# A change to a kernel

A Trainium2 kernel in raw Bass. Each change is traced through the code before it is run; then its result is given, and at the end why.

## The inputs

From the reference program:

~~~python
D_MODEL = 1024
BATCH = 1
SEQ = 512
DEPTH = 2
N_MIXERS = 2
N_META = 16
EXPAND = 2
E_POOL = EXPAND * D_MODEL
POOL_WINDOWS = (2, 4, 8, 16)
N_POOL_GROUPS = len(POOL_WINDOWS)
POOL_GROUP_DIM = E_POOL // N_POOL_GROUPS
E_HGRN = EXPAND * D_MODEL
HGRN_HEAD_DIM = 128
N_HGRN_HEADS = E_HGRN // HGRN_HEAD_DIM
CHUNK = 64
PAD_FRONT = (-N_META) % CHUNK
N_POOL_LAYERS = (DEPTH + 1) // 2
N_HGRN_LAYERS = DEPTH // 2
EPS = 1e-6
N_Q_HEADS = 8
N_KV_HEADS = 2
HEAD_DIM = 64
ATTN_WIDTH = N_Q_HEADS * HEAD_DIM
KV_WIDTH = N_KV_HEADS * HEAD_DIM
WINDOW = 128
ATTN_BLOCK = 128
GMLP_GROUPS = 4
GMLP_GROUP_DIM = 128
GMLP_WIDTH = GMLP_GROUPS * GMLP_GROUP_DIM
CHUNK_2 = 128
SPLITS = (ATTN_WIDTH, KV_WIDTH, KV_WIDTH, ATTN_WIDTH,
          GMLP_WIDTH, GMLP_WIDTH, GMLP_WIDTH, D_MODEL, D_MODEL)
IN_WIDTH = sum(SPLITS)
ALPHA = (2 * DEPTH) ** 0.25
BETA = (8 * DEPTH) ** -0.25
LN_EPS = 1e-5
_drawn_inputs = setup_inputs
def setup_inputs(seed=0):
    out = dict(first_inputs(seed))
    for name, value in second_inputs(seed + 1).items():
        if name != "x":
            out[name + "_2"] = value
    return out
def setup_inputs(seed=0):
    import zlib
    import numpy as np
    out = dict(_drawn_inputs(seed))
    spreads = {}
    factors = {'b_in_2': 8.0,
     'attn_sinks_2': 200.0,
     'gmlp_ln_g_2': 53.878,
     'gmlp_ln_b_2': 50.789,
     'w_spatial_2': 3.029,
     'b_spatial_2': 53.983,
     'b_out_2': 2.807,
     'w_branch_attn_2': 4.01}
    for name, (base, spread) in spreads.items():
        noise = np.random.default_rng([zlib.crc32(name.encode()), seed]).standard_normal(out[name].shape)
        drawn = base * np.exp(spread * noise) if base else spread * noise
        out[name] = __import__('jax').numpy.asarray(drawn.astype(out[name].dtype))
    for name, factor in factors.items():
        out[name] = (out[name] * factor).astype(out[name].dtype)
    return out
~~~

## The kernel

This version passes the check below. Parts that the changes do not touch are left out, as marked.

~~~python
from contextlib import ExitStack
import concourse.bass as bass
from concourse import mybir
F32 = mybir.dt.float32
F32R = mybir.dt.float32r
I32 = mybir.dt.int32
ALU = mybir.AluOpType
ACT = mybir.ActivationFunctionType
AX_X = mybir.AxisListType.X
P = 128
D = 1024
KT = D // P
META = 16
SEQ = 512
# ... lines 15 to 21 left out
CH = SEQ // P
# ... lines 23 to 90 left out
def program(nc, a, out):
    with ExitStack() as ctx:
        def sb(name, shape, dt=F32, where=ctx):
            return where.enter_context(nc.sbuf_tensor(name, shape, dt))
        def sem(name):
            return ctx.enter_context(nc.semaphore(name))
        acc = [ctx.enter_context(nc.psum_tensor(f"acc{s}", [P, 2, 512], F32)) for s in range(2)]
        aux = ctx.enter_context(nc.psum_tensor("aux", [P, 2, 512], F32))
        aux2 = ctx.enter_context(nc.psum_tensor("aux2", [P, 2, 512], F32))
# ... lines 100 to 116 left out
        ident = sb("ident", [P, P])
# ... lines 118 to 121 left out
        sq = [sqs[:, s, :] for s in range(2)]
        rstd = sb("rstd", [P, T])
        xns = sb("xns", [P, 2, T])
        xn = [xns[:, s, :] for s in range(2)]
# ... lines 126 to 151 left out
        with ExitStack() as in_b:
            fb, kb, gb = [], [], []
            q_second = sb("q_second", [P, 3, SEQ], where=in_b)
            for p in range(2):
                if p:
                    q_first = sb("q_first", [P, 3, SEQ], where=in_b)
                for bufs, name, w in ((fb, "fb", T), (kb, "kb", T), (gb, "gb", SEQ)):
# ... lines 159 to 163 left out
                    bufs.append([sb(f"{name}{p}{x}", [P, w], where=in_b) for x in range(2)])
# ... lines 165 to 179 left out
            kt = [sq[x][:, 0:SEQ - P].rearrange("p (c d) -> p c d", c=CH - 1) for x in range(2)]
            ktm = [sb(f"ktm{x}", [P, P], where=in_b) for x in range(2)]
            st = [sb(f"st{x}", [P, CH, P], where=in_b) for x in range(2)]
            og = [sq[x][:, 0:SEQ] for x in range(2)]
# ... lines 184 to 195 left out
        nd = sb("nd", [P, 2 * P], where=in_c)
# ... lines 197 to 205 left out
        sb("y_place", [P, PAD_C], where=in_c)
        with ExitStack() as before_g:
            ws = sb("ws", [P, 4, P], where=before_g)
# ... lines 209 to 215 stand in the diff
            qs_a = sb("qs_a", [P, 4, SEQ], F32R, where=made_from)
            za = sb("za", [P, 4, SEQ], where=made_from)
            ug = sb("ug", [P, 4, SEQ], where=made_from)
            zg = sb("zg", [P, 4, SEQ], where=made_from)
        yah = sb("yah", [P, 4, SEQ], F32R, where=in_c)
        yal = sb("yal", [P, 4, SEQ], F32R, where=in_c)
        ygh = sb("ygh", [P, 4, SEQ], F32R, where=in_c)
        ygl = sb("ygl", [P, 4, SEQ], F32R, where=in_c)
        with ExitStack() as before_m:
            kf = sb("kf", [P, SEQ], where=before_m)
            vf = sb("vf", [P, SEQ], where=before_m)
# ... lines 227 to 238 stand in the diff
        junk = sqs[:, :, :].rearrange("p s t -> p (s t)")[:, 0:D]
        def tokens_only(x):
            return x[:, :, :].rearrange("p k t -> p (k t)")[:, META:META + KT * SEQ].rearrange("p (k t) -> p k t", k=KT)
# ... lines 242 to 253 left out
        c_landed, mask_landed = sem("c_landed"), sem("mask_landed")
# ... lines 255 to 277 left out
        lc_landed, ws_full, ws_ready = sem("lc_landed"), sem("ws_full"), sem("ws_ready")
        sigc_ready = sem("sigc_ready")
        qs_high, qs_low = sem("qs_high"), sem("qs_low")
        kc_high, kc_low = sem("kc_high"), sem("kc_low")
        vn_step = sem("vn_step")
# ... lines 283 to 289 stand in the diff
        mix_full, yg_step = sem("mix_full"), sem("yg_step")
        yghi_ready, yglo_ready = sem("yghi_ready"), sem("yglo_ready")
        m_ready, mhi_ready, mlo_ready = sem("m_ready"), sem("mhi_ready"), sem("mlo_ready")
# ... lines 293 to 298 left out
        x_ready, xt_full, xthi_ready, xtlo_ready = (sem("x_ready"), sem("xt_full"), sem("xthi_ready"),
                                                    sem("xtlo_ready"))
        gb_landed, out_sent = sem("gb_landed"), sem("out_sent")
        passed = {"sp": sem("passed_sp"), "pool": sem("passed_pool"), "dve": sem("passed_dve")}
        def wait_apart(eng, name, *waits):
            for s, v in waits:
                eng.wait_ge(s, v)
            eng.sem_inc(passed[name], 1)
# ... lines 307 to 314 left out
        def split_hi(act, kind, m, landed, freed):
            act.wait_ge(raw_landed[(m // 2) % RAW], landed)
            if freed is not None:
                act.wait_ge(lin_done, freed)
            act.activation(piece(whi, kind, m), raw_view(kind, m), ACT.Copy).then_inc(hi_ready, 1)
        def split_lo(dve, kind, m, before):
            dve.wait_ge(hi_ready, before + m + 1)
            dve.tensor_tensor(piece(wlo, kind, m), raw_view(kind, m), piece(whi, kind, m),
                              ALU.subtract).then_inc(lo_ready, 1)
        def products(pe, dst, stat, mov, first, last):
            pe.matmul(dst, stat[0], mov[0], start=first, stop=False)
            pe.matmul(dst, stat[0], mov[1], start=False, stop=False)
            return pe.matmul(dst, stat[1], mov[0], start=False, stop=last)
        def unit(pe, slot, kind, m, half, K, rhs, tokens, k_wait=None, mid=None, late=None):
            hi, lo = piece(whi, kind, m), piece(wlo, kind, m)
            cols = slice(128 * half, 128 * half + 128)
            parts = [(0, 0 if rhs is of_xc else META, SEQ)] if tokens == SEQ else [(0, 0, TH), (1, TH, TH)]
            for n, (bank, t0, w) in enumerate(parts):
                for k in range(K):
                    if n == 0 and k_wait is not None:
# ... lines 335 to 337 left out
                    if mid is not None and k == K // 2 - 1 and tokens == SEQ:
                        mid()
                    if late is not None and n == 1 and k == K // 2 - 1:
                        late()
                if mid is not None and n == 0 and tokens == T:
# ... lines 343 to 350 left out
        def weighted_hi(act, v, k, wcol):
            act.activation(xhi[:, k, :], h[:, k, :], ACT.Copy, scale=vec1[:, wcol + k:wcol + k + 1])\
               .then_inc(xhi_ready, 1)
        def weighted_lo(dve, v, k, wcol):
            dve.wait_ge(xhi_ready, 8 * v + k + 1)
            dve.scalar_tensor_tensor(out=xlo[:, k, :], in0=h[:, k, :], scalar=vec1[:, wcol + k:wcol + k + 1],
                                     in1=xhi[:, k, :], op0=ALU.mult, op1=ALU.subtract).then_inc(xlo_ready, 1)
# ... lines 358 to 367 left out
        def x_turned(k):
            return (aux, aux2)[k % 4 // 2][:, k % 2, :]
# ... lines 370 to 421 left out
        def first_products(pe, par, x):
            l0 = first_at(par, x)
            both = qall[x][:, l0:l0 + 2, :]
            for c, n in [(c, n) for c in range(CH) for n in range(4)]:
                rows = slice(32 * n, 32 * n + 32)
# ... lines 427 to 430 left out
        def level_products(pe, level, par, x):
# ... lines 432 to 437 left out
            for c, n in [(c, n) for c in range(CH) for n in range(4)] if level <= MASKED else []:
                rows = slice(32 * n, 32 * n + 32)
# ... lines 440 to 516 left out
        def b_vector_step(dve, s, pair, par, z=(zhib, zlob)):
            def scores_read(level, x):
# ... lines 519 to 532 left out
                elif level > MASKED:
                    for n in range(64 // m):
                        rows = slice(2 * m * n, 2 * m * n + m)
# ... lines 536 to 576 left out
            elif s == S_KV:
                for x in range(2):
# ... lines 579 to 583 left out
                    dve.tensor_copy(st[x][:, 0, :], aux2[:, x, 0:P]).then_inc(st_ready, 1)
# ... lines 585 to 596 left out
            elif s == S_ON:
                for x in range(2):
# ... lines 599 to 604 left out
                    if par:
                        done = dve.scalar_tensor_tensor(out=og[x][:, :], in0=aux2[:, x, :], scalar=weight,
                                                        in1=gb[par][x][:, :], op0=ALU.mult, op1=ALU.mult)
                    for q in range(0 if par else 4):
                        rows = turned_rows[:, SEQ * x + P * q:SEQ * x + P * q + P].rearrange("p (c i) -> p c i", c=CH)
                        done = dve.scalar_tensor_tensor(out=by_chunks(og[x][:, :])[:, :, q, :], in0=rows, scalar=weight,
# ... lines 611 to 613 left out
                for x in range(2):
                    dve.wait_ge(zbhi_ready, 2 * pair + x + 1)
                    at = 2 * par + x
                    dve.tensor_tensor(z[1][:, at, :], og[x][:, :], z[0][:, at, :], ALU.subtract)\
                       .then_inc(zblo_ready, 1)
        def outputs_blocks(dve, pair):
            for x in range(2):
                dve.wait_ge(on_ready, 1 + 2 * pair + x + 1)
                dve.transpose(st[x].rearrange("p c d -> p (c d)").rearrange("p (b c i) -> p c b i", b=4, c=CH),
                              by_chunks(xn[x][:, 0:SEQ])).then_inc(ot_blocks, 1)
        def b_scalar_step(act, s, pair, par, z=(zhib, zlob)):
            if 1 <= s < GROUPS:
                g = s - 1
                m = 2 ** (2 * g + 1)
                for x in range(2):
                    act.wait_ge(q_step, q_after(pair, 2 * g + 1, x))
                    act.activation(first_halves(q_of(2 * g + 3, par, x), m), first_halves(q_of(2 * g + 2, par, x), m),
                                   ACT.Copy).then_inc(q_copied, 1)
                lo = 0 if m < META else META
                for x in range(2):
                    act.wait_ge(k_step, k_after(pair, 2 * g + 1, x))
                    act.activation(second_halves(k_of(2 * g + 3, par, x)[:, lo:T], m),
                                   second_halves(k_of(2 * g + 2, par, x)[:, lo:T], m), ACT.Copy)\
                       .then_inc(k_copied, 1)
            elif s == S_KT:
                for x in range(2):
                    act.wait_ge(kt_full, 2 * pair + x + 1)
                    act.activation(kt[x][:, :, :], aux[:, x, 0:3 * P].rearrange("p (c d) -> p c d", c=3),
                                   ACT.Copy).then_inc(kt_ready, 1)
                    act.activation(ktm[x][0:META, :], aux[0:META, x, 3 * P:4 * P], ACT.Copy).then_inc(kt_ready, 1)
            elif s == S_O:
                for x in range(2):
                    act.wait_ge(o_full, 2 * pair + x + 1)
                    for c in range(CH):
                        done = act.activation(sq[x][:, P * c:P * c + P], aux[:, x, P * c:P * c + P],
# ... lines 649 to 653 left out
                for x in range(2):
                    for c in range(CH):
                        r = CH * x + c
                        done = act.activation(xn[x][:, P * c:P * c + P], aux[:, x, P * c:P * c + P], ACT.Copy,
                                              scale=om[:, 24 + r:25 + r])
                    done.then_inc(on_ready, 1)
            elif s == S_ON:
                for x in range(2):
                    act.wait_ge(zb_ready, 1 + 2 * pair + x + 1)
                    act.activation(z[0][:, 2 * par + x, :], og[x][:, :], ACT.Copy).then_inc(zbhi_ready, 1)
        def pair_units(i, part):
            if part == "first":
# ... lines 666 to 670 left out
        def pair_half(part, i):
            if part == "first":
                return UB // 2
            if part == "last":
                return U7 // 2
            return UB // 2 + (4 if part == "odd" else 8) + (B_STEPS // 2) * i
# ... lines 677 to 682 stand in the diff
        for entry in C_PLAN:
            stage, index, kind, m, half, u = entry
            if kind == "vg":
# ... lines 686 to 701 left out
        def c_slots():
            att = 0
            order = []
            for entry in C_PLAN:
                stage, index, kind, m, half, u = entry
# ... lines 707 to 718 stand in the diff
                        side.append(("mix", index))
                    order.append((entry, q, side))
            return order
# ... lines 722 to 744 left out
        def _(sp):
            def const(dst, src):
                sp.dma_start(dst, src).then_inc(const_landed, 16)
            def x_part(rows, cols, landed):
                sp.dma_start(xt[:, rows.start // P:rows.stop // P, cols],
                             a["x"][0][rows, cols].rearrange("(c p) n -> p c n", p=P)).then_inc(landed, 16)
# ... lines 751 to 754 left out
            sp.dma_start(ident[:, :], a["c_ident"]).then_inc(first_landed, 16)
# ... lines 756 to 837 left out
            for i in range(DEPTH):
# ... lines 839 to 855 left out
                for n, (kind, src) in enumerate(chunks):
                    N = C_PIECES // 2 * i + n
                    if n == len(chunks) - 2:
                        sp.wait_ge(yalo_ready, 4 * i + 4)
# ... lines 860 to 872 left out
        def _(pool):
# ... lines 874 to 877 left out
            for k in range(1, KT):
# ... lines 879 to 881 left out
                pool.tensor_tensor(xn[0], sq[0] if k == 1 else xn[0], sq[k % 2], ALU.add).then_inc(sq_summed, 1)
# ... lines 883 to 919 left out
            pool.dma_start(nd[:, :], a["c_nd"]).then_inc(c_landed, 16)
            pool.dma_start(causal[:, :], a["c_causal"]).then_inc(c_landed, 16)
# ... lines 922 to 925 left out
        def _(pe):
# ... lines 927 to 940 left out
            def first_rows():
                pe.wait_ge(first_landed, 32)
                pe.transpose(acc[0][:, 0, NW0:FNW], rows1[NW0:FNW, :], ident[NW0:FNW, NW0:FNW]).then_inc(vec_full, 1)
# ... lines 944 to 948 left out
            def vectors():
                pe.wait_ge(const_landed, 16 * 6)
                pe.wait_ge(rstd_first, 2)
                pe.transpose(aux2[:, 0, 0:N_V1], rows1[:, :], ident[0:N_V1, 0:N_V1]).then_inc(vec_full, 1)
                pe.transpose(aux2[:, 1, 0:N_V2], rows2[:, :], ident[0:N_V2, 0:N_V2]).then_inc(vec_full, 1)
# ... lines 954 to 1063 left out
            def b_pair(i, part, process):
                pair, u0, p0 = pair_units(i, part)
                slot = 0
                def side():
# ... lines 1068 to 1071 left out
                for j, (what, x) in enumerate(PAIR_UNITS):
                    pe.wait_ge(acc_done[x], pair_half(part, i) + j // 2)
                    pe.wait_ge(lo_ready, p0 + j + 1 + CREDIT)
                    first = part == "first" and j == 0
                    unit(pe, x, "k8", j, 0, KT, of_x, T if what in "fi" else SEQ,
                         (lambda k: pe.wait_ge(xlo_ready, KT + k + 1)) if first else None, side,
# ... lines 1078 to 1086 left out
            b_pair(None, "first", None)
# ... lines 1088 to 1096 left out
            def g2_part(c, j):
# ... lines 1098 to 1100 left out
                for n in range(4):
                    pe.matmul(dst[:, P * n:P * n + P], h[:, 4 * j + n, META + P * c:META + P * c + P],
                              ident[:, :], start=(n == 0), stop=False, is_transpose=True)
# ... lines 1104 to 1116 left out
            def g3_part(dst, c, j, tiles, first, last):
                for k in tiles:
# ... lines 1119 to 1123 left out
                    mm = products(pe, dst[:, j, :], (zh[:, P * c:P * c + P], zl[:, P * c:P * c + P]),
                                  (hi[:, k % 2, :], lo[:, k % 2, :]), first and k == tiles[0],
# ... lines 1126 to 1140 left out
            def turn(b, c):
                pe.wait_ge(x_ready, 4 * b + c + 1)
                pe.wait_ge(xtlo_ready, 4 * b + c)
                dst = aux2
                for k in range(KT):
                    mm = pe.transpose(dst[:, k // 4, P * (k % 4):P * (k % 4) + P],
                                      xr[:, c, P * k:P * k + P], ident[:, :])
# ... lines 1148 to 1160 left out
            for j in range(2):
                g3_part(acc[1], 3, j, (0, 1, 2, 3), True, True)
                if j == 0:
# ... lines 1164 to 1172 stand in the diff
                        for x in range(2):
# ... lines 1174 to 1187 stand in the diff
                    lo = 0 if b else P
                    keys = slice(P * (b - 1) + lo, P * (b + 1))
                    for x in range(2):
                        q = qs[2 * p + x][:, P * b:P * b + P]
# ... lines 1192 to 1207 stand in the diff
                    for c in range(CH):
                        mm = pe.transpose(aux2[:, 0, P * c:P * c + P], vf[:, P * c:P * c + P], ident[:, :])
                    mm.then_inc(vtc_full, 1)
                elif what == "ws":
                    pe.wait_ge(lc_landed, 96 * i + 96)
                    for g in range(4):
# ... lines 1214 to 1221 stand in the diff
                    pe.wait_ge(yg_step, 1 + 12 * i + max(3 * n - 2, 0))
                    for c in range(CH):
                        mm = pe.matmul(aux[:, 1, P * c:P * c + P], vn[:, c, P * n:P * n + P], wst[:, n, :],
# ... lines 1225 to 1271 left out
            def wo_second(i, c):
                if c >= 2:
                    pe.wait_ge(y1_ready, 4 * i + c - 1)
                if i == DEPTH - 1 and c == CH - 1:
                    for dst, cols in ((aux[:, 1, 0:LAST], slice(0, LAST)), (aux2[:, 0, 0:512 - LAST], slice(LAST, 512))):
# ... lines 1277 to 1300 left out
            for i in range(DEPTH):
# ... lines 1302 to 1306 left out
                for (stage, index, kind, m, half, u), q, side in C_ORDER:
# ... lines 1308 to 1323 left out
                    else:
                        k_wait = None
                        if stage in ("bra", "brg"):
                            y, ready = ((yah, yal), yalo_ready) if stage == "bra" else ((ygh, ygl), yglo_ready)
# ... lines 1328 to 1333 left out
                    for what, n in side:
                        side_tensor(i, what, n)
                wo_first(i)
                for c in range(CH):
# ... lines 1338 to 1344 stand in the diff
            act.dma_start(mt[:, :], a["meta_tokens"]).then_inc(meta_landed, 16)
            act.dma_start(raw[0][:, 0:512].rearrange("p (k n) -> p k n", n=256), w_in_a[:, 0:2, 0:256])\
               .then_inc(first_half, 16)
            act.dma_start(xt[:, 0:2, 2 * P:4 * P], a["x"][0][0:2 * P, 2 * P:4 * P].rearrange("(c p) n -> p c n", p=P))\
               .then_inc(x_landed[1], 16)
            def row_squares(half, tiles):
                cols = slice(4 * P * half, 4 * P * half + 4 * P)
                act.wait_ge(x_landed[2 * half + 1], 16 if half else 32)
                for c in tiles:
                    if half and c < 2:
                        act.wait_ge(sx_ready, c + 1)
                    place = xsq[:, c, :] if c < 2 else (xn if half else sq)[c - 2][:, 0:4 * P]
                    act.activation(place, xt[:, c, cols], ACT.Square, accum_out=ss[:, c, half:half + 1])\
                       .then_inc(sx_ready, 1)
            def x_high(k):
                act.wait_ge(xt_turned, k + 1)
                act.activation(xhi[:, k, META:T], x_turned(k), ACT.Copy,
                               scale=vec1[:, NW0 + k:NW0 + k + 1]).then_inc(xhi_ready, 1)
            def half_hi(m):
                act.activation(piece(whi, "k8", m)[:, 0:4, :], raw_view("k8", m)[:, 0:4, :], ACT.Copy)\
                   .then_inc(half_high, 1)
            def rest_hi(m):
                act.activation(piece(whi, "k8", m)[:, 4:KT, :], raw_view("k8", m)[:, 4:KT, :], ACT.Copy)\
# ... lines 1368 to 1374 left out
            act.activation(xhi[:, :, 0:META], meta_w, ACT.Copy).then_inc(meta_high, 1)
# ... lines 1376 to 1398 left out
            act.activation(rstd[:, META:T], aux2[:, 0, :], ACT.Copy).then_inc(rstd_first, 1)
            act.activation(rstd[:, 0:META], aux2[:, 1, 0:META], ACT.Copy).then_inc(rstd_first, 1)
# ... lines 1401 to 1407 left out
            def u_hi(G, n):
                act.wait_ge(win_step, 1 + WIN_AT[G] + (G + 3) * (n + 1))
                act.activation(uhi[:, n, :], pu[n % 2][:, :], ACT.Copy).then_inc(uhi_ready, 1)
            for i in range(A_ITERS):
                for u, (gg, stage, n, kind, m, half) in enumerate(A_PLAN):
# ... lines 1413 to 1422 left out
                    if stage == "grp":
                        act.wait_ge(acc_done[slot], UA // 2 + (A_UNITS // 2) * i + u // 2 + 1)
                        act.activation(zhia[:, n, :], pz[slot][:, :], ACT.Copy).then_inc(zahi_ready, 1)
# ... lines 1426 to 1430 left out
                    if stage == "out" and G == NG - 1:
# ... lines 1432 to 1435 left out
                        act.activation(sq[n % 2][:, :], h[:, n, :], ACT.Square).then_inc(sq_ready, 1)
# ... lines 1437 to 1439 left out
            def b_pair(i, part, process, after):
# ... lines 1441 to 1443 left out
                def side():
# ... lines 1445 to 1504 left out
            b_pair(None, "first", None, "k8")
# ... lines 1506 to 1513 left out
            def last_norm_scalar():
                pair = 2 * NG - 1
                for x in range(2):
                    act.wait_ge(o_full, 2 * pair + x + 1)
                    for c in range(CH):
                        done = act.activation(sq[x][:, P * c:P * c + P], aux[:, x, P * c:P * c + P],
# ... lines 1520 to 1525 left out
                for c in range(CH):
                    done = act.activation(xn[1][:, P * c:P * c + P], aux[:, 1, P * c:P * c + P], ACT.Copy,
                                          scale=om[:, 24 + CH + c:25 + CH + c])
                done.then_inc(on_second, 1)
            for s in range(STEPS):
# ... lines 1531 to 1534 left out
                if s in (1, 2):
                    c = 1 + s
                    act.wait_ge(ht_full, c - 1)
                    act.activation(xr[:, c, :].rearrange("p (j n) -> p j n", j=2), acc[c % 2][:, :, :],
                                   ACT.Copy).then_inc(acc_done[c % 2], 1)
# ... lines 1540 to 1551 left out
            def turned_hi(b, c):
                act.wait_ge(xt_full, 4 * b + c + 1)
                src = aux2
                act.activation(xch[:, :, P * c:P * c + P],
                               src[:, :, :].rearrange("p j (k t) -> p (j k) t", t=P), ACT.Copy)\
# ... lines 1557 to 1579 left out
            deviation(0, 3)
            c_split_hi(3)
            turned_hi(0, 2)
# ... lines 1583 to 1612 stand in the diff
                act.wait_ge(lin_done, c_base(i))
                act.dma_start(brow[:, :], a["b_out_2"][i:i + 1, :].to_broadcast([P, D])).then_inc(brow_landed, 16)
                def rows(dst, src):
                    act.dma_start(dst, src).then_inc(lc_landed, 16)
                def row(name, w):
                    return a[name][i:i + 1, :].to_broadcast([P, w])
                rows(ws[:, :, :], a["w_spatial_2"].rearrange("l g t s -> t (l g) s")[:, 4 * i:4 * i + 4, :])
                rows(bvg[:, :], a["b_in_2"][i:i + 1, P * COL2["vg"]:P * COL2["vg"] + 512]
                     .to_broadcast([P, 512]))
                rows(gvg[:, :], row("gmlp_ln_g_2", 512))
                rows(bevg[:, :], row("gmlp_ln_b_2", 512))
                rows(bsp[:, :, :].rearrange("p g t -> p (g t)"),
                     a["b_spatial_2"].rearrange("l g t -> l (g t)")[i:i + 1, :].to_broadcast([P, 512]))
                rows(sinks[:, :], row("attn_sinks_2", 8))
                for (stage, index, kind, m, half, u), q, side in C_ORDER:
# ... lines 1628 to 1633 left out
                    if stage == "q":
# ... lines 1635 to 1639 left out
                        for x in range(2):
                            own = slice(HD * x, HD * x + HD)
                            act.activation(qs[2 * n + x][own, :], qf[n % 2][own, :], ACT.Copy).then_inc(qs_high, 1)
                    elif stage in ("k", "v"):
                        act.activation((kf if stage == "k" else vf)[:, :], psum, ACT.Identity, bias=b)\
                           .then_inc(acc_done[slot], 1)
                        if stage == "k":
                            act.wait_ge(acc_done[slot], c_done(i, u))
                            for kv in range(2):
                                for x in range(2):
                                    act.activation(kch[kv][HD * x:HD * x + HD, :],
                                                   kf[HD * kv:HD * kv + HD, :], ACT.Copy).then_inc(kc_high, 1)
                    elif stage in ("za", "zg"):
                        act.activation(sgc[slot][:, :], psum, ACT.Sigmoid, bias=b).then_inc(sigc_ready, 1)
                    elif stage == "u":
                        act.activation(ug[:, n, :], psum, ACT.Gelu, bias=b).then_inc(acc_done[slot], 1)
                    elif stage in ("ga", "gg"):
# ... lines 1657 to 1667 left out
                    for what, s in side:
                        if what == "att":
                            att_scalar(i, s, vn_gelu if stage == "vg" and q == 3 else None)
                        elif what == "vtc":
                            act.wait_ge(vtc_full, i + 1)
                            act.activation(vtc[:, :, :], aux2[:, 0, :].rearrange("p (c d) -> p c d", c=CH),
                                           ACT.Copy).then_inc(vtc_ready, 1)
                        elif what == "mix":
                            act.wait_ge(yg_step, 1 + 12 * i + 3 * s + 3)
                            act.activation(ygh[:, s, :], xn[s % 2][:, 0:SEQ], ACT.Copy).then_inc(yghi_ready, 1)
# ... lines 1678 to 1680 left out
                    if stage == "brg":
                        act.wait_ge(m_ready, 8 * i + index + 1)
                        act.activation(mhi[:, index, :], gac[:, n, :], ACT.Copy).then_inc(mhi_ready, 1)
# ... lines 1684 to 1708 left out
        def _(dve):
            for counted in (zb_ready, asc_ready, ya_ready, yg_step, k_ready, win_step,
                            qg_ready, qg_ready):
                dve.sem_inc(counted, 1)
            dve.sem_inc(lo_ready, CREDIT)
# ... lines 1714 to 1723 left out
            def x_low(k):
                dve.wait_ge(xhi_ready, k + 1)
                dve.scalar_tensor_tensor(out=xlo[:, k, META:T], in0=x_turned(k),
                                         scalar=vec1[:, NW0 + k:NW0 + k + 1], in1=xhi[:, k, META:T],
                                         op0=ALU.mult, op1=ALU.subtract).then_inc(xlo_ready, 1)
            def half_lo(m):
                dve.wait_ge(half_high, m + 1)
                dve.tensor_tensor(piece(wlo, "k8", m)[:, 0:4, :], raw_view("k8", m)[:, 0:4, :],
                                  piece(whi, "k8", m)[:, 0:4, :], ALU.subtract).then_inc(half_low, 1)
            def rest_lo(m):
                dve.wait_ge(hi_ready, m + 1)
                dve.tensor_tensor(piece(wlo, "k8", m)[:, 4:KT, :], raw_view("k8", m)[:, 4:KT, :],
                                  piece(whi, "k8", m)[:, 4:KT, :], ALU.subtract).then_inc(lo_ready, 1)
            x_low(0)
            dve.wait_ge(meta_high, 1)
            dve.tensor_tensor(xlo[:, :, 0:META], meta_w, xhi[:, :, 0:META], ALU.subtract).then_inc(meta_high, 1)
# ... lines 1740 to 1773 left out
            def bounds_first():
# ... lines 1775 to 1781 left out
                dve.tensor_tensor(lbt[:, 1, :], l0, lbt[:, 0, :], ALU.subtract).then_inc(lb_step, 1)
                dve.tensor_tensor(lbt[:, 2, :], l1, lbt[:, 0, :], ALU.subtract).then_inc(lb_step, 1)
            def bounds_last():
# ... lines 1785 to 1794 left out
                dve.tensor_tensor(lb[:, :], lbt[:, 2, :], lbt[:, 0, :], ALU.subtract).then_inc(lb_step, 1)
# ... lines 1796 to 1811 left out
            for i in range(A_ITERS):
                for u, (gg, stage, n, kind, m, half) in enumerate(A_PLAN):
# ... lines 1814 to 1883 left out
                    if i == 0 and u == 4:
                        dve.wait_ge(vec_full, 3)
                        dve.tensor_copy(vec1[:, FNW:N_V1], aux2[:, 0, FNW:N_V1]).then_inc(vec_ready, 1)
                        dve.tensor_copy(vec2[:, :], aux2[:, 1, 0:N_V2]).then_inc(vec_ready, 1)
# ... lines 1888 to 1891 left out
            def b_pair(i, part, process, after, hold=False):
# ... lines 1893 to 1895 left out
                def side():
# ... lines 1897 to 1957 left out
            def split_lo_at(p0, m, kind):
                dve.wait_ge(hi_ready, p0 + m + 1)
                dve.tensor_tensor(piece(wlo, kind, m), raw_view(kind, m), piece(whi, kind, m),
                                  ALU.subtract).then_inc(lo_ready, 1)
# ... lines 1962 to 2010 left out
            def turned_lo(b, c):
                dve.wait_ge(xthi_ready, 4 * b + c + 1)
                src = aux2
                dve.tensor_tensor(xcl[:, :, P * c:P * c + P],
                                  src[:, :, :].rearrange("p j (k t) -> p (j k) t", t=P),
                                  xch[:, :, P * c:P * c + P], ALU.subtract).then_inc(xtlo_ready, 1)
# ... lines 2017 to 2081 left out
            def y_second(i, c, held=False):
# ... lines 2083 to 2090 left out
                if i == DEPTH - 1 and c == CH - 1:
                    for half in range(2):
                        cols = slice(512 * half, 512 * half + 512)
                        dve.scalar_tensor_tensor(out=xr[:, c, cols], in0=xr[:, c, cols], scalar=lnst[:, c, 12:13],
                                                 in1=lng[:, cols], op0=ALU.subtract, op1=ALU.mult)\
# ... lines 2096 to 2102 left out
                dve.scalar_tensor_tensor(out=xr[:, c, :], in0=xr[:, c, :], scalar=lnst[:, c, 12:13], in1=lng,
                                         op0=ALU.subtract, op1=ALU.mult).then_inc(xg_ready, 1)
# ... lines 2105 to 2127 left out
            def q_low(i, n):
                for x in range(2):
# ... lines 2130 to 2132 left out
                    dve.tensor_tensor(head[other, :], qf[n % 2][own, :], head[own, :], ALU.subtract)\
                       .then_inc(qs_low, 1)
            def k_low(i):
                dve.wait_ge(kc_high, 4 * i + 4)
                for kv in range(2):
                    own = slice(HD * kv, HD * kv + HD)
                    for x in range(2):
                        dve.tensor_tensor(kcl[kv][HD * x:HD * x + HD, :], kf[own, :], kch[kv][own, :],
                                          ALU.subtract).then_inc(kc_low, 1)
            def att_vector(i, s):
                base = 16 * i
                if 1 <= s < len(ATT) + 1:
                    t = s - 1
                    lo, z = (0 if ATT[t][1] else P), t % 2
                    dve.wait_ge(aexp, 2 * (base + t) + 2)
                    dve.reciprocal(sm[z][:, 2, :], sm[z][:, 1, :]).then_inc(aprob, 1)
                    dve.wait_ge(aprob, 3 * (base + t) + 1)
                    for x in range(2):
                        dve.tensor_scalar(pr[z][:, x, lo:2 * P], pr[z][:, x, lo:2 * P], sm[z][:, 2, x:x + 1], None,
                                          ALU.mult).then_inc(aprob, 1)
                if s < len(ATT):
# ... lines 2154 to 2159 stand in the diff
                    for x in range(2):
                        dve.scalar_tensor_tensor(out=sc[z][:, x, lo:2 * P], in0=nd[:, lo:], scalar=SLOPES[2 * p + x],
                                                 in1=aux[:, x, lo:2 * P],
                                                 op0=ALU.mult, op1=ALU.add).then_inc(asc_ready, 1)
# ... lines 2164 to 2180 stand in the diff
                dve.wait_ge(mix_full, 4 * i + g + 1)
                dve.tensor_tensor(y.rearrange("p (c t) -> p c t", c=CH),
                                  aux[:, 1, :].rearrange("p (c t) -> p c t", c=CH),
# ... lines 2184 to 2189 left out
                dve.tensor_tensor(ygl[:, g, :], y, ygh[:, g, :], ALU.subtract).then_inc(yglo_ready, 1)
# ... lines 2191 to 2204 left out
            def vg_affine(i, c):
# ... lines 2206 to 2208 left out
                dve.scalar_tensor_tensor(out=v, in0=v, scalar=vgst[:, c, 6:7], in1=gvg[:, :],
                                         op0=ALU.subtract, op1=ALU.mult).then_inc(vgn, 1)
# ... lines 2211 to 2213 left out
            def merged_low(i, index):
                dve.wait_ge(mhi_ready, 8 * i + index + 1)
                dve.tensor_tensor(mlo[:, index, :], gac[:, index % 4, :], mhi[:, index, :], ALU.subtract)\
# ... lines 2217 to 2222 left out
            for i in range(DEPTH):
                for (stage, index, kind, m, half, u), q, side in C_ORDER:
# ... lines 2225 to 2227 left out
                    if stage in ("za", "zg"):
                        dve.wait_ge(sigc_ready, 8 * i + (4 if stage == "zg" else 0) + n + 1)
                        dve.scalar_tensor_tensor(out=(za if stage == "za" else zg)[:, n, :], in0=psum,
# ... lines 2231 to 2233 left out
                    elif stage == "vg" and q == 3:
                        dve.wait_ge(lin_done, step)
                        dve.wait_ge(lc_landed, 96 * i + 96)
# ... lines 2237 to 2239 left out
                    elif stage == "bra":
                        dve.wait_ge(lin_done, step)
                        dve.tensor_tensor(gac[:, n, :], psum, gac[:, n, :], ALU.mult).then_inc(acc_done[slot], 1)
                    elif stage == "ga" and index == 4:
                        merged_low(i, 3)
                    elif stage == "brg":
# ... lines 2246 to 2250 left out
                    elif stage in ("k", "v"):
# ... lines 2252 to 2255 left out
                    for what, s in side:
                        if what == "att":
# ... lines 2258 to 2269 left out
                    for what, s in side:
                        if what == "att":
                            att_vector_out(i, s)
                        elif what == "ws":
                            dve.wait_ge(c_landed, 32)
                            dve.wait_ge(ws_full, i + 1)
                            dve.tensor_tensor(wst[:, :, :], aux2[:, 1, :].rearrange("p (g t) -> p g t", g=4),
                                              causal[:, None, :].to_broadcast([P, 4, P]), ALU.mult)\
                               .then_inc(ws_ready, 1)
# ... lines 2279 to 2332 left out
    nd = np.where((dist >= 0) & (dist < P), -dist, -1e30)
# ... lines 2334 to 2351 left out
~~~

## The check

Each version is built for the chip and then run in the instruction-level simulator with its race detector on. The run must end, and the outputs must be finite and agree with the reference within bounds. A version can fail by a data race, a semaphore race, a deadlock, NaN or inf, wrong values, a read of memory that it has not written, or a refusal by the build. The simulator fills memory that was never written with NaN and refuses most reads of bytes that still belong to an earlier tile.

## Change 1, to the kernel above

~~~diff
--- before.py
+++ after.py
@@ -209,7 +209,7 @@
             qs_b = sb("qs_b", [P, 4, SEQ], F32R, where=before_g)
             with ExitStack() as in_rows:
                 brow = sb("brow", [P, D], where=in_rows)
-            pt_more = [sb(f"pt{s}", [P, 4, P], where=before_g) for s in (2, 3)]
+            pt_second = sb("pt_second", [P, 2, 4, 4, 32], where=before_g)
         gac = sb("gac", [P, 4, SEQ], where=in_c)
         ggc = sb("ggc", [P, 4, SEQ], where=in_c)
         with ExitStack() as made_from:
@@ -227,12 +227,15 @@
             vtc = sb("vtc", [P, CH, P], where=before_m)
             sc = [sb(f"sc{s}", [P, 2, 2 * P + 1], where=before_m) for s in range(2)]
             pr = [sb(f"pr{s}", [P, 2, 2 * P + 1], where=before_m) for s in range(2)]
-            pt = [sb(f"pt{s}", [P, 4, P], where=before_m) for s in range(2)] + pt_more
+            pt_first = sb("pt_first", [P, 2, 4, 4, 32], where=before_m)
+            pt_pairs = [pt_first, pt_second]
+            pt = [pt_pairs[t // 2][:, t % 2, :, :, :] for t in range(4)]
             sgc = [xn[0][:, 0:SEQ], rstd[:, 0:SEQ]]
         with ExitStack() as after_m:
             mlo = sb("mlo", [P, KT, SEQ], F32R, where=after_m)
         in_c.close()
         qs = [(qs_a, qs_b)[n // 4][:, n % 4, :] for n in range(8)]
+        pb = [rows[:, 0:SEQ].rearrange("p (b n j) -> p b n j", b=4, n=4) for rows in (sq[1], xn[1], kf)]
         qf = [s[:, :, :].rearrange("p x k -> p (x k)")[:, 0:SEQ] for s in sc]
         lng = sqs[:, :, :].rearrange("p s t -> p (s t)")[:, 0:D]
         lnb = xns[:, :, :].rearrange("p s t -> p (s t)")[:, 0:D]
@@ -283,7 +286,9 @@
         vtc_full, vtc_ready = sem("vtc_full"), sem("vtc_ready")
         asc_full, asc_ready, arow = sem("asc_full"), sem("asc_ready"), sem("arow")
         aexp, aprob, sink_ready = sem("aexp"), sem("aprob"), sem("sink_ready")
-        apt_full, apt_ready, ao_full = sem("apt_full"), sem("apt_ready"), sem("ao_full")
+        pb_ready, pb_sent = sem("pb_ready"), [sem(f"pb_sent{n}") for n in range(3)]
+        pt_landed = sem("pt_landed")
+        ao_full = sem("ao_full")
         ya_ready, yahi_ready, yalo_ready = sem("ya_ready"), sem("yahi_ready"), sem("yalo_ready")
         vgb_ready, vgg_ready, vgn, vgr_ready = (sem("vgb_ready"), sem("vgg_ready"), sem("vgn"),
                                                 sem("vgr_ready"))
@@ -677,6 +682,9 @@
         def c_base(i):
             return LC + C_STEPS * i
         ATT = [(p, b) for p in range(4) for b in range(CH)]
+        VALUES_AT = {10: 0, 14: 1, 17: 2, 19: 3}
+        BACK_AT = {4: 0, 6: 1, 10: 2, 11: 3, 14: 4, 15: 5, 17: 6, 18: 7}
+        p_turn = nc.dram_tensor("p_turn", (32, len(ATT), 4, SEQ), F32).ap()
         STEP_OF = {}
         FREED = {}
         n_steps = 0
@@ -707,12 +715,13 @@
                 for q in range(4 if kind == "vg" else 1):
                     side = []
                     if stage == "za" and index == 0:
-                        side.append(("vtc", 0))
-                        side.append(("ws", 0))
+                        pass
                     elif att < len(ATT) and stage in ("za", "u", "vg", "zg", "ga", "gg"):
                         side.append(("att", att))
+                        if att == 6:
+                            side += [("vtc", 0), ("ws", 0)]
                         att += 1
-                    elif att < len(ATT) + 3 and att >= len(ATT):
+                    elif att <= max(VALUES_AT) and att >= len(ATT):
                         side.append(("att", att))
                         att += 1
                     if stage in ("gg",) and index < 4:
@@ -1164,9 +1173,10 @@
                     turn(0, 1)
             def att_tensor(i, s):
                 base = 16 * i
-                for t in range(s - 6, s - 2) if s >= 6 and s % 4 == 2 else ():
+                for t in range(4 * VALUES_AT[s], 4 * VALUES_AT[s] + 4) if s in VALUES_AT else ():
                     p, b = ATT[t]
-                    pe.wait_ge(apt_ready, 1 + base + t + 1)
+                    if b == 0:
+                        pe.wait_ge(pt_landed, 32 * (base + t + 4))
                     if b == 0:
                         pe.wait_ge(ya_ready, 1 + 4 * i + p)
                     for kb_ in range(0 if b else 1, 2):
@@ -1174,14 +1184,13 @@
                             kv = (2 * p + x) // 4
                             mm = pe.matmul(aux2[HD * x:HD * x + HD, 1, P * b:P * b + P],
                                            vtc[:, b - 1 + kb_, HD * kv:HD * kv + HD],
-                                           pt[t % 4][:, 2 * x + kb_, :],
+                                           pt[t % 4][:, :, 2 * x + kb_, :],
                                            start=(kb_ == (0 if b else 1)), stop=(kb_ == 1))
                     mm.then_inc(ao_full, 1)
                 if s < len(ATT):
                     p, b = ATT[s]
                     if s == 0:
                         pe.wait_ge(kc_low, 4 * i + 4)
-                        pe.wait_ge(ws_ready, i + 1)
                     if b == 0:
                         pe.wait_ge(qs_low, 8 * i + 2 * p + 2)
                     pe.wait_ge(asc_ready, 1 + 2 * (base + s))
@@ -1192,16 +1201,6 @@
                         pe.matmul(aux[:, x, lo:2 * P], q, kch[p // 2][:, keys], start=True, stop=False)
                         mm = pe.matmul(aux[:, x, lo:2 * P], q, kcl[p // 2][:, keys], start=False, stop=True)
                     mm.then_inc(asc_full, 1)
-                if 2 <= s < len(ATT) + 2:
-                    t = s - 2
-                    b = ATT[t][1]
-                    pe.wait_ge(aprob, 3 * (base + t) + 3)
-                    pe.wait_ge(apt_ready, 1 + base + t)
-                    for x in range(2):
-                        for kb_ in range(0 if b else 1, 2):
-                            mm = pe.transpose(aux2[:, 0, P * (2 * x + kb_):P * (2 * x + kb_ + 1)],
-                                              pr[t % 2][:, x, P * kb_:P * kb_ + P], ident[:, :])
-                    mm.then_inc(apt_full, 1)
             def side_tensor(i, what, n):
                 if what == "vtc":
                     pe.wait_ge(acc_done[1], c_done(i, 5))
@@ -1214,8 +1213,9 @@
                         mm = pe.transpose(aux2[:, 1, P * g:P * g + P], ws[:, g, :], ident[:, :])
                     mm.then_inc(ws_full, 1)
                 elif what == "att":
-                    if n == 0:
+                    if n == min(VALUES_AT):
                         pe.wait_ge(vtc_ready, i + 1)
+                        pe.wait_ge(ws_ready, i + 1)
                     att_tensor(i, n)
                 else:
                     pe.wait_ge(vn_step, 4 * i + 4)
@@ -1338,7 +1338,6 @@
                     wo_second(i, c)
         @block.scalar
         def _(act):
-            act.sem_inc(apt_ready, 1)
             act.sem_inc(on_ready, 1)
             act.dma_start(xt[:, 0:2, 0:2 * P], a["x"][0][0:2 * P, 0:2 * P].rearrange("(c p) n -> p c n", p=P))\
                .then_inc(x_landed[0], 16)
@@ -1583,30 +1582,36 @@
             turned_hi(0, 3)
             def att_scalar(i, s, between=None):
                 base = 16 * i
+                if between is not None:
+                    between()
                 if 2 <= s < len(ATT) + 2:
-                    t = s - 2
-                    z, first = t % 2, (0 if ATT[t][1] else 1)
-                    act.wait_ge(apt_full, base + t + 1)
-                    if t >= 4:
-                        act.wait_ge(ao_full, base + t - 3)
+                    n = base + s - 2
+                    act.wait_ge(pb_ready, 2 * n + 2)
+                    act.dma_start(p_turn[:, s - 2, :, :].rearrange("p a n -> a p n"), pb[n % 3].rearrange("p b n j -> p (b n j)")).then_inc(pb_sent[n % 3], 16)
+                if s in BACK_AT:
+                    t = 2 * BACK_AT[s]
+                    for n in (base + t, base + t + 1):
+                        act.wait_ge(pb_sent[n % 3], 16 * (n // 3) + 16)
                     if t == 2:
                         act.wait_ge(res_ready, 4 * i + 4)
-                    act.activation(pt[t % 4][:, :, :].rearrange("p (x k) q -> p x k q", x=2)[:, :, first:, :],
-                                   aux2[:, 0, :].rearrange("p (x k q) -> p x k q", x=2, k=2)[:, :, first:, :],
-                                   ACT.Copy).then_inc(apt_ready, 1)
-                if between is not None:
-                    between()
+                    if base + t >= 4:
+                        act.wait_ge(ao_full, base + 4 * (t // 4))
+                    for b in range(4):
+                        act.dma_start(pt_pairs[t // 2 % 2][32 * b:32 * b + 32, :, :, :, :].rearrange("p t a n j -> p (t a) (n j)"),
+                                      p_turn[:, t:t + 2, :, P * b:P * b + P].rearrange("p t a n -> p (t a) n")).then_inc(pt_landed, 16)
                 if s < len(ATT):
                     lo, z = (0 if ATT[s][1] else P), s % 2
                     act.wait_ge(arow, base + s + 1)
+                    if i and s < 2:
+                        act.wait_ge(pb_ready, 2 * (base + s - 1))
                     for x in range(2):
                         act.activation(pr[z][:, x, lo:], sc[z][:, x, lo:], ACT.Exp,
                                        bias=sm[z][:, 0, x:x + 1], accum_out=sm[z][:, 1, x:x + 1])\
                            .then_inc(aexp, 1)
-                if s >= 3 and ATT[s - 3][1] == CH - 1:
-                    p = ATT[s - 3][0]
+                if s in VALUES_AT:
+                    p = VALUES_AT[s]
                     act.wait_ge(ya_ready, 1 + 4 * i + p + 1)
-                    act.activation(yah[:, p, :], sq[p % 2][:, 0:SEQ], ACT.Copy).then_inc(yahi_ready, 1)
+                    act.activation(yah[:, p, :], sq[0][:, 0:SEQ], ACT.Copy).then_inc(yahi_ready, 1)
             for i in range(DEPTH):
                 def bias(col):
                     return vec2[:, NIN2 * i + col:NIN2 * i + col + 1]
@@ -2154,6 +2159,9 @@
                     p, b = ATT[s]
                     lo, z = (0 if b else P), s % 2
                     if b < 2:
+                        if s == 0:
+                            dve.wait_ge(c_landed, 32)
+                            dve.wait_ge(lc_landed, 96 * i + 96)
                         dve.tensor_copy(sc[z][:, :, 2 * P:2 * P + 1], sinks[:, 2 * p:2 * p + 2].unsqueeze(2))\
                            .then_inc(sink_ready, 1)
                     dve.wait_ge(asc_full, base + s + 1)
@@ -2164,17 +2172,31 @@
                     dve.wait_ge(asc_ready, 1 + 2 * (base + s) + 2)
                     dve.wait_ge(sink_ready, 8 * i + 2 * p + min(b, 1) + 1)
                     dve.tensor_reduce(sm[z][:, 0, :], sc[z][:, :, lo:], AX_X, ALU.max, negate=True).then_inc(arow, 1)
+                if 1 <= s < len(ATT) + 1:
+                    t = s - 1
+                    first, z = (0 if ATT[t][1] else 1), t % 2
+                    dve.wait_ge(aprob, 3 * (base + t) + 3)
+                    n = base + t
+                    if n >= 3:
+                        dve.wait_ge(pb_sent[n % 3], 16 * (n // 3))
+                    for x in range(2):
+                        dve.transpose(pb[n % 3][:, :, 2 * x + first:2 * x + 2, :].rearrange("p b k j -> p k b j"),
+                                      pr[z][:, x, P * first:2 * P].rearrange("p (k b j) -> p k b j", b=4, j=32))\
+                           .then_inc(pb_ready, 1)
             def att_gate(i, s):
-                if s >= 3 and ATT[s - 3][1] == CH - 1:
-                    p = ATT[s - 3][0]
-                    dve.wait_ge(ao_full, 16 * i + s - 2)
-                    dve.tensor_tensor(sq[p % 2][:, 0:SEQ], aux2[:, 1, :], za[:, p, :], ALU.mult)\
+                if s in VALUES_AT:
+                    p = VALUES_AT[s]
+                    dve.wait_ge(ao_full, 16 * i + 4 * p + 4)
+                    if 4 * i + p:
+                        dve.wait_ge(yahi_ready, 4 * i + p)
+                        dve.wait_ge(yalo_ready, 4 * i + p)
+                    dve.tensor_tensor(sq[0][:, 0:SEQ], aux2[:, 1, :], za[:, p, :], ALU.mult)\
                        .then_inc(ya_ready, 1)
             def att_vector_out(i, s):
-                if s >= 3 and ATT[s - 3][1] == CH - 1:
-                    p = ATT[s - 3][0]
+                if s in VALUES_AT:
+                    p = VALUES_AT[s]
                     dve.wait_ge(yahi_ready, 4 * i + p + 1)
-                    dve.tensor_tensor(yal[:, p, :], sq[p % 2][:, 0:SEQ], yah[:, p, :], ALU.subtract)\
+                    dve.tensor_tensor(yal[:, p, :], sq[0][:, 0:SEQ], yah[:, p, :], ALU.subtract)\
                        .then_inc(yalo_ready, 1)
             def mix_vector(i, g):
                 y, w0 = xn[g % 2][:, 0:SEQ], 12 * i + 3 * g
~~~

### Trace

1. Hunks in order.
- `pt_more` becomes `pt_second`, [P,2,4,4,32].
- `pt` becomes views of `pt_first`/`pt_second`. `pb` is new: views of sq[1], xn[1], kf.
- Semaphores: apt_full and apt_ready go; pb_ready, three pb_sent and pt_landed come.
- `VALUES_AT`, `BACK_AT` and DRAM `p_turn` (32,16,4,512) are new.
- Sides: vtc and ws move from za 0 to after att 6; att runs to s=19.
- PE: values follow VALUES_AT, the transposes go, ws_ready moves to n=10.
- ACT: store and load DMAs, `between()` first, yah read from sq[0].
- DVE: constant waits at s=0, 32x32 transposes into pb, gate and low part through sq[0].

2. Space. Two old tiles of 4·128·4 = 2048 bytes equal one new tile of 2·4·4·32·4 = 4096 bytes, in both places. Nothing grows. In `before_g`, ws is at 0-2048, qs_b at 2048-10240, and brow and then pt_second at 10240-14336. brow's earlier use is covered by `if t == 2: act.wait_ge(res_ready, 4 * i + 4)`, since t=2 is the first load into pt_second in a layer.

3. Does the layout give the transpose? With q = 32A+jq and key = 32b+j, the DVE block transpose gives pb[32A+j, b, 2x+k, jq] = pr[32A+jq, x, 128k+32b+j]. The VectorE transpose works in 32x32 blocks, as the Trainium skill's VectorE page says, and the views keep 32 contiguous elements innermost. The store puts this at p_turn[j, t, A, 128b+32(2x+k)+jq]. The load for b fills partitions 32b+j with [t, A, n, jq]. The moving operand `pt[t % 4][:, :, 2 * x + kb_, :]` is then [key, A, jq], 128 columns in query order. Values are right. The SBUF side of the store walks partitions only in dim 0 as [128,512]; the DRAM side is [4,32,512] with the same order and count. Whether the builder wants equal ranks is not shown.

4. b=0 blocks, t=0,4,8,12: `first`=1, so slots 2x of pb are not written, yet the store reads all 512 columns. Is any byte unwritten? For n=0 the place is sq[1], filled by the norm outputs (`sq[x][:, P * c:P * c + P]`). For n=4 it is xn[1], filled by n=1; n=8 is kf, filled by n=2 and n=5. The stale slots are never multiplied, as `range(0 if b else 1, 2)` skips kb 0.

5. pb reuse. DVE for n=3 waits pb_sent[0] ≥ 16, one store. For n=16 it waits pb_sent[1] ≥ 80, stores 1,4,7,10,13: five. ACT issues store n only after pb_ready ≥ 2n+2, hence after store n-3 has landed. No two DMAs in flight share a pb_sent, so a full multiple of 16 means landed data, which is the condition of the DMA page.

6. pt_landed is shared by the load DMAs of all groups, eight to a group. Can another group's increments meet a wait? At s=10 PE wants 32·4 = 128 = pairs 0,1 × 4 × 16. Pair 2 waits ao_full ≥ base+4, which PE raises after that wait. Pairs 4 and 6 wait for 8 and 12, and layer 1's pair 0 for 16. Only one group is in flight at a time and every wait wants its total; the last is 32·32 = 1024. This also orders pt_first and pt_second against PE's reads.

7. DRAM order. A pair's load waits both stores: s=4 needs n=0,1 (issued at 2,3); s=6 needs 2,3; s=10 needs 4,5; s=11 needs 6,7; s=14 needs 8,9; s=15 needs 10,11 (issued 12,13); s=17 needs 12,13; s=18 needs 14,15 (issued 16,17). Layer 1's stores come after ACT saw ya_ready for p=3, behind ao_full 16 and pt_landed 512, so layer 0's loads are finished.

8. pr reuse without the removed PE wait. ACT at s≥2 waits pb_ready for s-2 before the Exp. At layer 1, s=0 waits 2·15 = 30, which is n=14, and s=1 waits 32, which is n=15. Both counts fit.

9. Removed waits around aux2. The prob transposes used bank 0; within the attention steps it now holds only vtc. Values write bank 1 at n=10, after vtc_ready and ws_ready. Value group p waits ya_ready ≥ 1+4i+p, the gate's read of p-1. The sinks and nd reads moved ahead of ws; `dve.wait_ge(c_landed, 32)` and `lc_landed, 96 * i + 96` cover them.

10. sq[0] is now single. The gate waits yahi and yalo ≥ 4i+p, so the previous reads are over. sq[1] and xn[1] hold lng and lnb at a layer's end; layer 1 reaches its first transpose through x_ready and the turned inputs. ACT's next write of kf follows its own wait for store 14. DVE's first write of kf (n=2) follows k_low on DVE and kc_low, through PE's asc_full.

11. Does mix write xn[1] while a store reads it? C_PLAN is unseen. If za, u, vg, zg carry s=0..14, then s=15..18 fall on the next four entries. Interleaved ga/gg would have made gg 1 write ggc[1] (10240-12288) over the old pt[2] before s=18 read it, which a passing version cannot do. That supports ga 0-3 and then gg 0 with s=19. Then mix 1, at gg 1, follows DVE's gate(19), behind pt_landed 512 and hence all stores. ggc[1] too is written after ACT's ya_ready wait at s=19.

12. Deadlock at s=10: ACT first runs vn_gelu, waiting on DVE. DVE's att_vector(10) needs aexp of 9, asc_full 10 and store 6 (issued at s=8). The gate needs ao_full 4, from loads issued at s=4 and 6. None needs ACT's s=10. At s=17 ACT waits ao_full 12, which needs pairs 4,5 (s=14,15). At s=6 vtc and ws need nothing from later steps. No cycle appears.

13. The riskiest new access is the refill of pt under one shared semaphore; `act.wait_ge(ao_full, base + 4 * (t // 4))` closes it. The remainder is the unseen plan order, hidden users of sq[1] or xn[1], and the builder's view of the store's differing ranks. No printed line fails, so the forecast is that the version passes.

Verdict before the run: it passes the check (chance of passing: 79 in 100).

### Result

The version passed the check. It also gave the right result on a Trainium2 chip.

## Why change 1 passed

A near version failed with a data race:

~~~text
RaceCondition: Single-core race (core 0)
READ(nd) without proper synchronization with prior op WRITE(nd) that updates c_landed to 16, but this READ only waited on c_landed >= 0. The prior op is SDMA packets on SWDGE queue 0 (qPoolDynamic) engines 0,1,2,3,4,5,6,7,8,9,10,11,12,13,14,15 (#0 on engine 0).
Prior Instruction I-767 :  PL DMACopy wait:S[x_ready]>=4 out=[dt.float32@nd_set:[[256, 128], [1, 256]]] in=[dt.float32@in_c_nd_set:[[256, 128], [1, 256]]] queue=qPoolDynamic mode=Copy oob_is_err=True cce_op=AluOpType.bypass single_packet=False ant_dge_precooked=False  update:S[c_landed]+=16
[cut]
~~~

From that version to this one:

~~~diff
--- before.py
+++ after.py
@@ -2161,4 +2161,5 @@
                     if b < 2:
                         if s == 0:
+                            dve.wait_ge(c_landed, 32)
                             dve.wait_ge(lc_landed, 96 * i + 96)
                         dve.tensor_copy(sc[z][:, :, 2 * P:2 * P + 1], sinks[:, 2 * p:2 * p + 2].unsqueeze(2))\
~~~

The riskiest place is the vector engine's first read of `nd`, `in0=nd[:, lo:]` at s=0. In the earlier kernel, the `ws` side work ran at `za` 0, before attention step 0. Its `dve.wait_ge(c_landed, 32)` there, written for `causal`, also covered `nd`. Change 1 moves `ws` behind attention step 6, so seven steps would read `nd` before that wait.

The new line `dve.wait_ge(c_landed, 32)` under `if s == 0:` restores the order. Two Pool-queue DMAs, `nd` and `causal`, each add 16. Only 32 shows that both landed, since an intermediate value does not say which bytes have.

The near version lacks exactly this line. Its message names the `nd` write by `I-767`, which updates `c_landed` to 16, and a read that "only waited on c_landed >= 0". The reading instruction is cut from the message; it is likely the step 0 `scalar_tensor_tensor`. The remaining `lc_landed` wait counts six DMAs of the scalar queue and says nothing about Pool's.

The deciding rule comes from the message and from the DMA page: a reader must be ordered after the completion of the DMA that wrote the bytes, here by its own wait for the full completion increments. The near version on a chip: not run.

The trace in hindsight. The forecast was right. Step 9 decided it: it saw that the `nd` and `sinks` reads moved ahead of `ws`, and named both waits. Step 3 holds: the block transpose puts key j on the partition, so the element is pb[32A+j, b, 2x+k, jq], as the step writes, and the p_turn and load indices follow from it. Step 11, and the placing of `vn_gelu` at s=10 in step 12, rest on the left-out `C_PLAN`. The pass settles step 3's doubt about the store's ranks and shows no collision on `xn[1]` in this schedule.

To carry over. When side work moves later in an engine's program, list every wait inside it and check which earlier reads, of other buffers too, relied on it. Here one `c_landed` wait guarded both `causal` and `nd`.
